# A change to a kernel

A Trainium2 kernel in Tile. Each change is traced through the code before it is run; then its result is given, and at the end why.

## The reference

~~~python
import math
import jax, jax.numpy as jnp
from jax import lax
import numpy as np
D_MODEL = 1024
BATCH = 1
SEQ = 512
DEPTH = 1
D_MIX = D_MODEL
D_A = D_MIX // 2
D_B = D_MIX // 2
BLK = 128
A_HEADS = 4
A_HD = D_A // A_HEADS
HEAD_DIM = 64
N_HEADS = D_B // HEAD_DIM
N_KV = 2
GQA = N_HEADS // N_KV
WINDOW = 128
NUM_BUCKETS = 32
MAX_DIST = 128
D_IN = 2 * D_A + D_B + 2 * N_KV * HEAD_DIM
N_GROUPS = 4
E_PER_GROUP = 8
N_EXPERTS = N_GROUPS * E_PER_GROUP
TOP_K = 2
D_FF_E = 256
PLE_DIM = 256
EPS = 1e-6
kernel_name = "hymba_gmlp_swa_hmoe_layer"
def rmsnorm(x, g):
    x32 = x.astype(jnp.float32)
    y = x32 * lax.rsqrt(jnp.mean(x32 * x32, axis=-1, keepdims=True) + EPS)
    return (y * g.astype(jnp.float32)).astype(x.dtype)
def layernorm(x, g, b):
    x32 = x.astype(jnp.float32)
    mu = jnp.mean(x32, axis=-1, keepdims=True)
    var = jnp.mean(jnp.square(x32 - mu), axis=-1, keepdims=True)
    y = (x32 - mu) * lax.rsqrt(var + EPS)
    return (y * g.astype(jnp.float32) + b.astype(jnp.float32)).astype(x.dtype)
def t5_bucket(rel):
    n = NUM_BUCKETS // 2
    max_exact = n // 2
    ret = jnp.where(rel > 0, n, 0)
    a = jnp.abs(rel)
    large = max_exact + (jnp.log(jnp.maximum(a, 1).astype(jnp.float32) / max_exact)
                         / math.log(MAX_DIST / max_exact) * (n - max_exact)).astype(jnp.int32)
    large = jnp.minimum(large, n - 1)
    return ret + jnp.where(a < max_exact, a, large)
def gmlp_group(u, v, ln_g, ln_b, w_s, b_s):
    B, S, _ = v.shape
    nc = S // BLK
    v = layernorm(v, ln_g, ln_b).reshape(B, nc, BLK, A_HEADS, A_HD)
    sv = jnp.einsum("hij,bcjhd->bcihd", w_s, v) + b_s.T[:, :, None]
    return u * sv.reshape(B, S, D_A)
def band(t):
    B, S = t.shape[:2]
    nb = S // BLK
    tp = jnp.pad(t, ((0, 0), (BLK, BLK), (0, 0), (0, 0)))
    tb = tp.reshape(B, nb + 2, BLK, N_KV, HEAD_DIM)
    return jnp.concatenate([tb[:, :-2], tb[:, 1:-1], tb[:, 2:]], axis=2)
def windowed_gqa(q, k, v, sink, bias_table):
    B, S, _ = q.shape
    nb = S // BLK
    q = q.reshape(B, nb, BLK, N_KV, GQA, HEAD_DIM)
    kb = band(k.reshape(B, S, N_KV, HEAD_DIM))
    vb = band(v.reshape(B, S, N_KV, HEAD_DIM))
    s = jnp.einsum("bnqkgd,bnjkd->bnkgqj", q, kb).astype(jnp.float32) * (HEAD_DIM ** -0.5)
    i = jnp.arange(BLK, dtype=jnp.int32)[:, None]
    j = jnp.arange(3 * BLK, dtype=jnp.int32)[None, :]
    rel = j - BLK - i
    bias = bias_table.astype(jnp.float32)[t5_bucket(rel)]
    bias = jnp.transpose(bias, (2, 0, 1)).reshape(N_KV, GQA, BLK, 3 * BLK)
    kpos = jnp.arange(nb, dtype=jnp.int32)[:, None, None] * BLK - BLK + j[None]
    valid = (jnp.abs(rel)[None] <= WINDOW) & (kpos >= 0) & (kpos < S)
    s = jnp.where(valid[None, :, None, None], s + bias, -1e30)
    sk = sink.astype(jnp.float32).reshape(N_KV, GQA, 1, 1)
    m = jnp.maximum(jnp.max(s, axis=-1, keepdims=True), sk)
    e = jnp.exp(s - m)
    denom = jnp.sum(e, axis=-1, keepdims=True) + jnp.exp(sk - m)
    pr = (e / denom).astype(vb.dtype)
    o = jnp.einsum("bnkgqj,bnjkd->bnqkgd", pr, vb)
    return o.reshape(B, S, N_HEADS * HEAD_DIM)
def hier_moe(xt, w_rg, b_rg, w_re, b_re, w_gate, w_up, w_down):
    T = xt.shape[0]
    rows = jnp.arange(T)
    pg = jax.nn.softmax((xt @ w_rg + b_rg).astype(jnp.float32), axis=-1)
    g_idx = jnp.argmax(pg, axis=-1)
    pg_top = pg[rows, g_idx]
    le = (xt @ w_re + b_re).astype(jnp.float32).reshape(T, N_GROUPS, E_PER_GROUP)
    pe = jax.nn.softmax(le[rows, g_idx], axis=-1)
    top_v, top_i = lax.top_k(pe, TOP_K)
    w = pg_top[:, None] * top_v / jnp.sum(top_v, axis=-1, keepdims=True)
    eidx = g_idx[:, None] * E_PER_GROUP + top_i
    comb = jnp.zeros((T, N_EXPERTS), jnp.float32).at[rows[:, None], eidx].add(w).astype(xt.dtype)
    y = jnp.zeros_like(xt)
    for e in range(N_EXPERTS):
        hdn = jax.nn.silu(xt @ w_gate[e]) * (xt @ w_up[e])
        y = y + comb[:, e:e + 1] * (hdn @ w_down[e])
    return y
def setup_inputs(seed: int = 0) -> dict:
    key = jax.random.key(seed)
    ks = jax.random.split(key, 32)
    def nrm(k, shape, scale):
        return jax.random.normal(k, shape, jnp.float32) * scale
    def gain(k, shape):
        return 1.0 + nrm(k, shape, 0.02)
    L = DEPTH
    return {
        "x": nrm(ks[0], (BATCH, SEQ, D_MODEL), 1.0),
        "p": nrm(ks[1], (DEPTH, BATCH, SEQ, PLE_DIM), 1.0),
        "rel_bias": nrm(ks[2], (NUM_BUCKETS, N_HEADS), 0.5),
        "g_mix": gain(ks[3], (L, D_MODEL)),
        "w_in": nrm(ks[4], (L, D_MODEL, D_IN), D_MODEL ** -0.5),
        "ln_v_g": gain(ks[5], (L, D_A)),
        "ln_v_b": nrm(ks[6], (L, D_A), 0.02),
        "w_spatial": nrm(ks[7], (L, A_HEADS, BLK, BLK), BLK ** -0.5),
        "b_spatial": 1.0 + nrm(ks[8], (L, A_HEADS, BLK), 0.1),
        "sink": nrm(ks[9], (L, N_HEADS), 0.5),
        "g_out_grp": gain(ks[10], (L, D_MIX)),
        "w_out": nrm(ks[11], (L, D_MIX, D_MODEL), D_MIX ** -0.5),
        "g_ffn": gain(ks[12], (L, D_MODEL)),
        "w_router_group": nrm(ks[13], (L, D_MODEL, N_GROUPS), D_MODEL ** -0.5),
        "b_router_group": nrm(ks[14], (L, N_GROUPS), 0.01),
        "w_router_expert": nrm(ks[15], (L, D_MODEL, N_EXPERTS), D_MODEL ** -0.5),
        "b_router_expert": nrm(ks[16], (L, N_EXPERTS), 0.01),
        "w_gate_e": nrm(ks[17], (L, N_EXPERTS, D_MODEL, D_FF_E), D_MODEL ** -0.5),
        "w_up_e": nrm(ks[18], (L, N_EXPERTS, D_MODEL, D_FF_E), D_MODEL ** -0.5),
        "w_down_e": nrm(ks[19], (L, N_EXPERTS, D_FF_E, D_MODEL), D_FF_E ** -0.5),
        "w_ple_proj": nrm(ks[20], (L, PLE_DIM, D_MODEL), PLE_DIM ** -0.5),
        "g_ple": gain(ks[21], (L, D_MODEL)),
        "w_ple_gate": nrm(ks[22], (L, D_MODEL, D_MODEL), D_MODEL ** -0.5),
        "b_ple_gate": nrm(ks[23], (L, D_MODEL), 0.02),
        "g_final": gain(ks[24], (D_MODEL,)),
    }
def reference(x, p, rel_bias, g_mix, w_in, ln_v_g, ln_v_b, w_spatial, b_spatial, sink,
              g_out_grp, w_out, g_ffn, w_router_group, b_router_group, w_router_expert,
              b_router_expert, w_gate_e, w_up_e, w_down_e, w_ple_proj, g_ple, w_ple_gate,
              b_ple_gate, g_final):
    B, S, D = x.shape
    h = x
    c0, c1, c2 = D_A, 2 * D_A, 2 * D_A + D_B
    c3 = c2 + N_KV * HEAD_DIM
    for i in range(DEPTH):
        a = rmsnorm(h, g_mix[i])
        z = a @ w_in[i]
        uv = jax.nn.gelu(z[..., :c1])
        y_a = gmlp_group(uv[..., :c0], uv[..., c0:c1], ln_v_g[i], ln_v_b[i],
                         w_spatial[i], b_spatial[i])
        y_b = windowed_gqa(z[..., c1:c2], z[..., c2:c3], z[..., c3:], sink[i], rel_bias)
        y = jnp.concatenate([rmsnorm(y_a, g_out_grp[i, :D_A]),
                             rmsnorm(y_b, g_out_grp[i, D_A:])], axis=-1)
        h = h + y @ w_out[i]
        m = rmsnorm(h, g_ffn[i]).reshape(B * S, D)
        h = h + hier_moe(m, w_router_group[i], b_router_group[i], w_router_expert[i],
                         b_router_expert[i], w_gate_e[i], w_up_e[i], w_down_e[i]).reshape(B, S, D)
        gate = jax.nn.sigmoid((h @ w_ple_gate[i] + b_ple_gate[i]).astype(jnp.float32)).astype(h.dtype)
        h = h + gate * rmsnorm(p[i] @ w_ple_proj[i], g_ple[i])
    return rmsnorm(h, g_final)
_drawn_inputs = setup_inputs
def setup_inputs(seed=0):
    import zlib
    import numpy as np
    out = dict(_drawn_inputs(seed))
    spreads = {}
    factors = {'ln_v_g': 19.358,
     'ln_v_b': 16.063,
     'sink': 8.0,
     'g_out_grp': 9.385,
     'b_router_group': 33.845,
     'b_router_expert': 23.592,
     'g_ple': 146.283,
     'b_ple_gate': 64.0,
     'g_final': 23.073,
     'b_spatial': 3.998,
     'g_ffn': 7.487}
    for name, (base, spread) in spreads.items():
        noise = np.random.default_rng([zlib.crc32(name.encode()), seed]).standard_normal(out[name].shape)
        drawn = base * np.exp(spread * noise) if base else spread * noise
        out[name] = __import__('jax').numpy.asarray(drawn.astype(out[name].dtype))
    for name, factor in factors.items():
        out[name] = (out[name] * factor).astype(out[name].dtype)
    return out
~~~

## The kernel

This version passes the check below. Parts that the changes do not touch are left out, as marked.

~~~python
import math
from contextlib import ExitStack
import numpy as np
import concourse.bass as bass
import concourse.tile as tile
from concourse import mybir
from concourse._compat import with_exitstack
F32 = mybir.dt.float32
F32R = mybir.dt.float32r
BF = mybir.dt.bfloat16
I32 = mybir.dt.int32
AF = mybir.ActivationFunctionType
# ... lines 13 to 20 stand in the diff
def f32(v):
    return v.bitcast(F32)
@with_exitstack
def layer(ctx, tc, I, out, dbg=None):
    nc = tc.nc
    V, S, G, T, Y = nc.vector, nc.scalar, nc.gpsimd, nc.tensor, nc.sync
    pool = ctx.enter_context(tc.tile_pool(name="sb", bufs=1))
    pp = ctx.enter_context(tc.tile_pool(name="ps", bufs=1, space=bass.MemoryType.PSUM))
    dr = ctx.enter_context(tc.tile_pool(name="dr", bufs=1, space=bass.MemoryType.DRAM))
    bank = [pp.tile([128, 512], F32, name=f"bank{i}") for i in range(8)]
    m_dr = dr.tile([512, 1024], F32, name="m_dr")
    h_dr = dr.tile([512, 1024], F32, name="h_dr")
    y_dr = dr.tile([2176, 1024], F32, name="y_dr")
    class Region:
        n = 0
        def __init__(self, place, dt=F32):
            Region.n += 1
            self.words = SIZE[place]
            self.t = pool.tile([128, self.words], dt, tag=place, name=f"{place}_{Region.n}")
            self.top = 0
        def __call__(self, n, *dims, dt=None):
            o = self.top
            self.top += n
            assert self.top <= self.words, (self.top, self.words)
            v = self.t[:, o:o + n]
            if dt is not None:
                v = v.bitcast(dt)
# ... lines 48 to 54 stand in the diff
    trif = cst[:, 384:512]
    onesf = cst[:, 512:640]
    rev32 = cst[:, 640:672]
    tokp1 = cst[:, 672:676]
    gmix = cst[:, 676:684]
    gout = cst[:, 684:692]
    bsT = cst[:, 692:696]
# ... lines 62 to 87 stand in the diff
        V.tensor_scalar(y.bitcast(I32), s.bitcast(I32), -0.5, 1597463007.0, op0=OP.mult, op1=OP.add)
        for _ in range(3):
            if n == 1:
                V.tensor_scalar(w, y, y, s, op0=OP.mult, op1=OP.mult)
            else:
                V.tensor_tensor(w, y, y, op=OP.mult)
                V.tensor_tensor(w, w, s, op=OP.mult)
            V.tensor_scalar(w, w, -0.5, 1.5, op0=OP.mult, op1=OP.add)
            V.tensor_tensor(y, y, w, op=OP.mult)
    def split(hi, lo, raw, g):
        S.activation(hi, raw, AF.Copy, scale=g)
        V.scalar_tensor_tensor(lo, raw, g, f32(hi), op0=OP.mult, op1=OP.subtract)
    def mm3(ps, lh, ll, rh, rl, first, last):
        T.matmul(ps, lh, rh, start=first, stop=False)
        T.matmul(ps, lh, rl, start=False, stop=False)
        T.matmul(ps, ll, rh, start=False, stop=last)
    S.dma_start(cst, I["cst"])
    S.dma_start(wr, I["wr"].rearrange("p (a b) -> p a b", a=8))
# ... lines 106 to 135 left out
        S.activation(r, r, AF.Square, accum_out=ss[:, t:t + 1])
    rsqrt(rst, ss, 4, 1.0 / 1024, st(4))
    V.tensor_scalar(rsth, rst, 0.5, None, op0=OP.mult)
# ... lines 139 to 142 left out
    fc, fd = Region("c"), Region("d")
# ... lines 144 to 159 left out
    V.tensor_tensor(k32, bank[4], rbc, op=OP.mult)
# ... lines 161 to 172 left out
        V.scalar_tensor_tensor(q_, bank[g], 0.125, rbc, op0=OP.mult, op1=OP.mult)
# ... lines 174 to 179 left out
    fa = Region("a")
# ... lines 181 to 244 left out
        S.activation(gtmp, ps, AF.Square, scale=r)
        G.tensor_scalar(gtmp, gtmp, 0.044715 * c, c, op0=OP.mult, op1=OP.add)
        V.scalar_tensor_tensor(gtmp, ps, r, gtmp, op0=OP.mult, op1=OP.mult)
        S.activation(gtmp, gtmp, AF.Tanh)
        S.activation(o, ps, AF.Copy, scale=rsth[:, t:t + 1])
        V.scalar_tensor_tensor(o, gtmp, 1.0, o, op0=OP.add, op1=OP.mult)
# ... lines 251 to 270 left out
        S.activation(v, u, AF.Square, accum_out=gl[:, 4:5])
# ... lines 272 to 304 left out
    fa, fc = Region("a"), Region("c")
    mt = [fa(1024), fa(1024)]
    gffn = fa(1024)
    mT = [fc(1024, 8, 128), fc(1024, 8, 128)]
    R = Region("d")
    S.dma_start(gffn, I["gffn"].to_broadcast([128, 1024]))
    lgT = R(128)
    lg = R(36)
    c4, G1, pen, eg = R(4), R(4), R(4), R(4)
    lm, sc = R(32), R(32)
    OH = R(4 * 48, dt=BF).rearrange("p (a b) -> p a b", a=4, b=96)
    E1 = R(64, dt=BF).rearrange("p (a b) -> p a b", a=4, b=32)
    E2 = R(64, dt=BF).rearrange("p (a b) -> p a b", a=4, b=32)
    KO = OH[:, :, 32:64]
    r1, r2, w1, w2, k1, k2, ps_ = (R(4) for _ in range(7))
    t1, t2, t3, t4, t5 = (R(4) for _ in range(5))
    RH = R(128, 2, 64)
# ... lines 322 to 327 stand in the diff
            c = slice(n * 512, n * 512 + 512)
            for k in range(4):
                mm3(bank[n], tok(ybh, t, k), tok(ybl, t, k), wbh[:, k, c], wbl_[k // 2][:, k % 2, c], k == 0, k == 3)
            V.scalar_tensor_tensor(h1[:, t, c], bank[n], rb[:, t:t + 1], h1[:, t, c], op0=OP.mult, op1=OP.add)
        rows = slice(t * 128, (t + 1) * 128)
        Y.dma_start(h_dr[rows, :], h1[:, t])
        m = mt[t % 2]
        S.activation(m, h1[:, t], AF.Square, accum_out=ssm[:, 0:1])
        rsqrt(ssm[:, 1:2], ssm[:, 0:1], 1, 1.0 / 1024, t5[:, 0:1])
        V.scalar_tensor_tensor(m, h1[:, t], ssm[:, 1:2], gffn, op0=OP.mult, op1=OP.mult)
        Y.dma_start(m_dr[rows, :], m)
        for i in range(8):
            T.transpose(bank[3 + i // 4][:, (i % 4) * 128:(i % 4 + 1) * 128], m[:, i * 128:(i + 1) * 128], ident)
        x = mT[t % 2]
        S.activation(flat(x[:, 0:4]), bank[3], AF.Copy)
        V.tensor_copy(flat(x[:, 4:8]), bank[4])
# ... lines 344 to 349 left out
    def route(t):
# ... lines 351 to 363 left out
        V.tensor_reduce(v1, lm, axis=AX.X, op=OP.max)
        V.scalar_tensor_tensor(sc, lm, v1, rev32, op0=OP.is_equal, op1=OP.mult)
        V.tensor_reduce(q1, sc, axis=AX.X, op=OP.max)
        V.tensor_scalar(E1[:, t], sc, q1, None, op0=OP.is_equal)
        V.scalar_tensor_tensor(lm, E1[:, t], -2e30, lm, op0=OP.mult, op1=OP.add)
        V.tensor_reduce(v2, lm, axis=AX.X, op=OP.max)
        V.scalar_tensor_tensor(sc, lm, v2, rev32, op0=OP.is_equal, op1=OP.mult)
        V.tensor_reduce(q2, sc, axis=AX.X, op=OP.max)
        V.tensor_scalar(E2[:, t], sc, q2, None, op0=OP.is_equal)
        V.tensor_tensor(d, v2, v1, op=OP.subtract)
# ... lines 374 to 384 left out
        T.matmul(c, tris, OH[:, t, 0:64], start=t == 0, stop=True)
        V.scalar_tensor_tensor(sc, E1[:, t], 1.0, c[:, 0:32], op0=OP.mult, op1=OP.mult, accum_out=k1[:, t:t + 1])
        V.scalar_tensor_tensor(sc, E2[:, t], 1.0, c[:, 0:32], op0=OP.mult, op1=OP.mult, accum_out=k2[:, t:t + 1])
        V.scalar_tensor_tensor(sc, KO[:, t], 1.0, c[:, 32:64], op0=OP.mult, op1=OP.mult, accum_out=ps_[:, t:t + 1])
        for i, (E, k, w) in enumerate(((E1, k1, w1), (E2, k2, w2))):
            V.tensor_scalar(lgT, iotaD, k[:, t:t + 1], None, op0=OP.is_equal)
            V.tensor_scalar(RH[:, i, 0:32], E[:, t], tokp1[:, t:t + 1], None, op0=OP.mult)
            V.tensor_scalar(RH[:, i, 32:64], E[:, t], w[:, t:t + 1], None, op0=OP.mult)
            T.matmul(bank[7][:64, 0:128], RH[:, i], lgT, start=t == 0 and i == 0, stop=t == 3 and i == 1,
# ... lines 394 to 397 left out
    V.tensor_copy(tblT[:64], bank[7][:64, 0:128])
    T.transpose(bank[7][:, 128:192], tblT[:64], ident[:64, :64])
    V.tensor_copy(tbl, bank[7][:, 128:192])
    for p, o in ((slice(0, 64), 0), (slice(64, 128), 1)):
        V.tensor_scalar(tblT[p, 0:16], tbl[p, o:32:2], 0.0, 4096.0, op0=OP.is_equal, op1=OP.mult)
# ... lines 403 to 604 stand in the diff
        comb = d0(128, 4, 32)
        col, ev = d0(4), d0(1)
# ... lines 607 to 613 stand in the diff
            Y.dma_start(xg[t % 2], m_dr[rows, :])
            for i in range(8):
                T.transpose(bank[i // 4][:, (i % 4) * 128:(i % 4 + 1) * 128], xg[t % 2][:, i * 128:(i + 1) * 128], ident)
            for i in range(2):
                V.tensor_copy(flat(x[:, t, 4 * i:4 * i + 4]), bank[i])
# ... lines 619 to 621 left out
        with tc.For_i(0, 32, 1):
            V.tensor_scalar(ei, ev, 128.0, tokp1[:, 0:1], op0=OP.mult, op1=OP.add)
            V.tensor_scalar(ei, ei, -1.0, None, op0=OP.add)
            G.indirect_dma_start(out=d2.t[:, :], out_offset=None, in_=I["we"].rearrange("e p f -> (e p) f"),
                                 in_offset=bass.IndirectOffsetOnAxis(ap=ei, axis=0))
            for t in range(4):
                V.scalar_tensor_tensor(lm, iota32, ev, comb[:, t], op0=OP.is_equal, op1=OP.mult,
                                       accum_out=col[:, t:t + 1])
                b = bank[2 + t % 2]
                for k in range(8):
                    T.matmul(b, x[:, t, k], gu[:, k], start=k == 0, stop=k == 7)
                S.activation(sg, b[:, 0:256], AF.Silu)
                V.tensor_tensor(sg, b[:, 256:512], sg, op=OP.mult)
                for i in range(2):
                    T.transpose(bank[4][:, i * 128:(i + 1) * 128], sg[:, i * 128:(i + 1) * 128], ident)
                V.tensor_copy(flat(hT), bank[4][:, 0:256])
                for n in range(2):
                    c = slice(n * 512, n * 512 + 512)
                    for k in range(2):
                        T.matmul(bank[5 + n], hT[:, k], dn[:, k, c], start=k == 0, stop=k == 1)
# ... lines 642 to 652 stand in the diff
def bucket(rel):
    n, exact = 16, 8
    a = np.abs(rel)
    large = exact - 1 + sum((a >= lo).astype(np.int64) for lo in (8, 12, 16, 23, 32, 46, 64, 91))
    return np.where(rel > 0, n, 0) + np.where(a < exact, a, large)
def lay_out(inputs):
# ... lines 659 to 661 left out
    x = np.asarray(inputs["x"])[0]
    a["x"] = c(x)
    w_in = np.asarray(inputs["w_in"])[0].reshape(8, 128, 1792).transpose(1, 0, 2)
    q = w_in[:, :, 1024:1536].reshape(128, 8, 2, 4, 64).transpose(0, 1, 3, 2, 4).reshape(128, 8, 512)
    a["xwq"] = c(np.concatenate([x.T.reshape(8, 128, 512).transpose(1, 0, 2), q, w_in[:, :, 1536:]], axis=2))
    a["wvu"] = c(np.concatenate([w_in[:, :, 512:1024], w_in[:, :, 0:512]], axis=2))
    a["lnrow"] = c(np.concatenate([np.asarray(inputs["ln_v_g"]), np.asarray(inputs["ln_v_b"])]))
    a["wst"] = c(np.asarray(inputs["w_spatial"])[0].transpose(2, 0, 1).reshape(128, 512))
    a["gffn"] = c(np.asarray(inputs["g_ffn"]))
    w_out = np.asarray(inputs["w_out"])[0]
    wa = w_out[:512].reshape(4, 128, 1024)
    wb = w_out[512:].reshape(2, 4, 64, 1024).transpose(1, 0, 2, 3).reshape(4, 128, 1024)
    a["wo"] = c(np.concatenate([wa, wb]).transpose(1, 0, 2))
    gg = np.asarray(inputs["g_out_grp"])[0]
    ga = gg[:512].reshape(4, 128)
    gb = gg[512:].reshape(2, 4, 64).transpose(1, 0, 2).reshape(4, 128)
    i = np.arange(128)[:, None]
    rel = np.arange(384)[None, :] - 128 - i
    b = np.asarray(inputs["rel_bias"])[bucket(rel)].transpose(0, 2, 1)
    a["bias"] = c(np.where(np.abs(rel)[:, None, :] <= 128, b, f(-1e30)).reshape(128, 3072))
    wr = np.concatenate([np.asarray(inputs["w_router_group"])[0], np.asarray(inputs["w_router_expert"])[0]], axis=1)
    a["wr"] = c(wr.reshape(8, 128, 36).transpose(1, 0, 2).reshape(128, 288))
    we = np.empty((32, 128, 6144), f)
    gu = we[:, :, :4096].reshape(32, 128, 8, 512)
    gu[..., :256] = np.asarray(inputs["w_gate_e"])[0].reshape(32, 8, 128, 256).transpose(0, 2, 1, 3)
    gu[..., 256:] = np.asarray(inputs["w_up_e"])[0].reshape(32, 8, 128, 256).transpose(0, 2, 1, 3)
    we[:, :, :4096] = gu.reshape(32, 128, 4096)
    we[:, :, 4096:] = np.asarray(inputs["w_down_e"])[0].reshape(32, 2, 128, 1024).transpose(0, 2, 1, 3).reshape(32, 128, 2048)
    a["we"] = we
# ... lines 691 to 697 stand in the diff
    cols = [
        np.eye(128, dtype=f),
        full(np.tile(np.arange(64, dtype=f), 2)),
        full(np.arange(128, dtype=f)),
        (t[:, None] < t[None, :]).astype(f),
        np.ones((128, 128), f),
        full(32 - np.arange(32, dtype=f)),
        (t[:, None] + 128 * np.arange(4)[None, :] + 1).astype(f),
        np.asarray(inputs["g_mix"])[0].reshape(8, 128).T,
        np.concatenate([ga, gb]).T,
        np.asarray(inputs["b_spatial"])[0].T,
# ... lines 709 to 717 stand in the diff
def build(arrays, dbg=None):
    import concourse.bacc as bacc
    nc = bacc.Bacc("TRN2", target_bir_lowering=False, num_devices=1)
    I = {n: nc.dram_tensor(f"in_{n}", a.shape, mybir.dt.from_np(a.dtype), kind="ExternalInput").ap() for n, a in arrays.items()}
    out = nc.dram_tensor("out_0", (512, 1024), F32, kind="ExternalOutput").ap()
    d = {n: nc.dram_tensor(f"dbg_{n}", s, F32, kind="ExternalOutput").ap() for n, s in (dbg or {}).items()}
    with tile.TileContext(nc) as tc:
        layer(tc, I, out, d)
    return nc
def kernel(**inputs):
    from concourse.bass_utils import run_bass_kernel_spmd as run
    arrays = lay_out(inputs)
    nc = build(arrays)
    r = run(nc, [{f"in_{n}": a for n, a in arrays.items()}], core_ids=[0])
    return r.results[0]["out_0"].reshape(1, 512, 1024)
~~~

## The check

Each version is built for the chip and then run in the instruction-level simulator with its race detector on. The run must end, and the outputs must be finite and agree with the reference within bounds. A version can fail by a data race, a semaphore race, a deadlock, NaN or inf, wrong values, a read of memory that it has not written, or a refusal by the build. The simulator fills memory that was never written with NaN and refuses most reads of bytes that still belong to an earlier tile. Tile gives a tile its slot at its first write; tiles of one tag take their slots in the order in which the code first writes them, while other ready work may be reordered; a deadlock over slots is found when the kernel is built.

## Change 1, to the kernel above

~~~diff
--- before.py
+++ after.py
@@ -13,8 +13,10 @@
 OP = mybir.AluOpType
 AX = mybir.AxisListType
 EPS = 1e-6
-TEST = False
-DONE = (6, 10, 13, 15)
+TEST = 0
+DONE = (3, 6, 9, 10, 11, 13)
+P_IN = (3, 3, 6, 6, 8, 8, 11, 12)
+P_AT = (5, 6, 8, 9, 10, 11, 13, 14)
 SIZE = dict(a=3072, b=2048, c=2048, d=1024, **{f"s{i}": 6144 for i in range(7)})
 def flat(v):
     return v.rearrange("p a b -> p (a b)")
@@ -48,7 +50,7 @@
             if len(dims) == 2:
                 v = v.rearrange("p (a b) -> p a b", a=dims[0], b=dims[1])
             return v
-    cst = pool.tile([128, 784], F32, name="cst")
+    cst = pool.tile([128, 792], F32, name="cst")
     ident = cst[:, 0:128]
     iotaD = cst[:, 128:256]
     iota128 = cst[:, 256:384]
@@ -62,26 +64,30 @@
     rbias = cst[:, 696:732]
     sinkb = cst[:, 732:740]
     rev4 = cst[:, 740:744]
-    iota4 = cst[:, 744:748]
-    iota32 = cst[:, 748:780]
+    iota32 = cst[:, 744:776]
+    first9 = cst[:, 776:785]
+    half = cst[:, 785:786]
+    pmod = cst[:, 786:787]
     wr = pool.tile([128, 8, 36], F32, name="wr")
     tris = pool.tile([128, 128], BF, name="tris")
     oness = pool.tile([128, 128], BF, name="oness")
-    small = pool.tile([128, 160], F32, name="small")
+    small = pool.tile([128, 200], F32, name="small")
     gtmp = pool.tile([128, 512], F32, name="gtmp")
     idx = small[:, 0:16].bitcast(I32)
     wcol = small[:, 16:32]
-    fidx = small[:, 32:44].bitcast(I32)
-    jidx = small[:, 44:45].bitcast(I32)
-    widx = small[:, 45:46].bitcast(I32)
-    jw = small[:, 46:47]
-    bad = small[:, 47:48].bitcast(I32)
-    fst = small[:, 48:56]
-    stq = [56]
+    fidx = small[:, 32:56].bitcast(I32)
+    jidx = small[:, 56:57].bitcast(I32)
+    widx = small[:, 57:58].bitcast(I32)
+    jw = small[:, 58:59]
+    bad = small[:, 59:60].bitcast(I32)
+    late = small[:, 60:61].bitcast(I32)
+    fst = small[:, 64:72]
+    place_ = small[:, 72:96]
+    stq = [96]
     def st(n=1):
         o = stq[0]
         stq[0] += n
-        assert stq[0] <= 160
+        assert stq[0] <= 200
         return small[:, o:o + n]
     def rsqrt(y, s, n, c, w):
         V.tensor_scalar(s, s, c, EPS, op0=OP.mult, op1=OP.add)
@@ -322,6 +328,8 @@
     tbl = R(64)
     TT = R(96)
     tblT = lgT
+    RX, VR = R(8, 2, 4), R(12, 3, 4)
+    th, c8, R24 = R(36, 4, 9), R(32, 4, 8), R(24, 3, 8)
     ssm = st(2)
     def project(t):
         for n in range(2):
@@ -403,202 +411,367 @@
         V.scalar_tensor_tensor(idx[p], tblT[p, 0:16], -1.0, tbl[p, o:32:2], op0=OP.add, op1=OP.add)
         V.tensor_copy(wcol[p], tbl[p, 32 + o:64:2])
     def tables():
+        oh = gtmp.rearrange("p (a b) -> p a b", a=4, b=128)
+        e4 = gtmp[:, 0:128].rearrange("p (a b) -> p a b", a=4, b=32)
         for s in range(4):
-            T.matmul(bank[2][:, 0:96], oness, OH[:, s, :], start=s == 0, stop=s == 3)
-        V.tensor_copy(TT, bank[2][:, 0:96])
+            T.matmul(bank[7][:, 0:96], oness, OH[:, s, :], start=s == 0, stop=s == 3)
+        V.tensor_copy(TT, bank[7][:, 0:96])
         over = sc
         V.tensor_scalar(over, TT[:, 0:32], 64.5, None, op0=OP.is_gt)
         V.scalar_tensor_tensor(lm, over, 1.0, iota32, op0=OP.mult, op1=OP.mult, accum_out=t1[:, 0:1])
         V.tensor_scalar(t1[:, 0:1], t1[:, 0:1], 31.0, 128.0, op0=OP.min, op1=OP.mult)
         V.tensor_scalar(widx, t1[:, 0:1], tokp1[:, 0:1], -1.0, op0=OP.add, op1=OP.add)
+        yield
         for i, (E, k, w) in enumerate(((E1, k1, w1), (E2, k2, w2))):
             V.tensor_scalar(t3, k, -64.0, None, op0=OP.add)
+            V.tensor_tensor(e4, E, over[:, None, :].to_broadcast([128, 4, 32]), op=OP.mult)
+            V.tensor_reduce(t1, e4, axis=AX.X, op=OP.add)
+            V.tensor_tensor(RX[:, 0], tokp1, t1, op=OP.mult)
+            V.tensor_tensor(RX[:, 1], w, t1, op=OP.mult)
+            V.tensor_tensor(oh, iota128[:, None, :].to_broadcast([128, 4, 128]),
+                            t3[:, :, None].to_broadcast([128, 4, 128]), op=OP.is_equal)
             for t in range(4):
-                V.scalar_tensor_tensor(lm, E[:, t], 1.0, over, op0=OP.mult, op1=OP.mult, accum_out=t1[:, 1:2])
-                V.tensor_scalar(RH[:, i, 0:1], tokp1[:, t:t + 1], t1[:, 1:2], None, op0=OP.mult)
-                V.tensor_scalar(RH[:, i, 1:2], w[:, t:t + 1], t1[:, 1:2], None, op0=OP.mult)
-                V.tensor_scalar(lgT, iota128, t3[:, t:t + 1], None, op0=OP.is_equal)
-                T.matmul(bank[7][:2, 256:384], RH[:, i, 0:2], lgT, start=i == 0 and t == 0, stop=i == 1 and t == 3,
+                T.matmul(bank[7][:2, 256:384], RX[:, 0:2, t], oh[:, t], start=i == 0 and t == 0, stop=i == 1 and t == 3,
                          skip_group_check=True)
+            yield
         V.tensor_copy(tblT[:2], bank[7][:2, 256:384])
         T.transpose(bank[7][:, 384:386], tblT[:2], ident[:2, :2])
         V.tensor_copy(t1[:, 0:2], bank[7][:, 384:386])
         V.tensor_scalar(t1[:, 2:3], t1[:, 0:1], 0.0, 4096.0, op0=OP.is_equal, op1=OP.mult)
         V.scalar_tensor_tensor(jidx, t1[:, 2:3], -1.0, t1[:, 0:1], op0=OP.add, op1=OP.add)
         V.tensor_copy(jw, t1[:, 1:2])
-        for r, k in ((r1, k1), (r2, k2)):
-            V.tensor_scalar(r, r, -64.0, 2176.0, op0=OP.mult, op1=OP.add)
+        yield
+        V.tensor_copy(VR[:, 0], tokp1)
+        for i, (r_, k) in enumerate(((r1, k1), (r2, k2))):
+            r = VR[:, 1 + i]
+            V.tensor_scalar(r, r_, -64.0, 2176.0, op0=OP.mult, op1=OP.add)
             V.tensor_scalar(t1, r, -1.0, -64.0, op0=OP.mult, op1=OP.add)
             V.scalar_tensor_tensor(t1, k, 63.5, t1, op0=OP.is_gt, op1=OP.mult)
             V.tensor_tensor(r, r, k, op=OP.add)
             V.tensor_tensor(r, r, t1, op=OP.add)
             V.tensor_scalar(r, r, 2175.0, None, op0=OP.min)
+        yield
+        V.tensor_tensor(e4, KO, TT[:, None, 64:96].to_broadcast([128, 4, 32]), op=OP.mult)
+        V.tensor_reduce(t2, e4, axis=AX.X, op=OP.add)
+        V.tensor_tensor(ps_, ps_, t2, op=OP.add)
+        V.tensor_tensor(th, first9[:, None, :].to_broadcast([128, 4, 9]),
+                        ps_[:, :, None].to_broadcast([128, 4, 9]), op=OP.is_le)
+        V.tensor_reduce(t2, th, axis=AX.X, op=OP.add)
+        V.tensor_tensor(c8, th[:, :, 0:8], th[:, :, 1:9], op=OP.subtract)
+        V.scalar_tensor_tensor(t2, t2, -64.0, ps_, op0=OP.mult, op1=OP.add)
+        V.tensor_scalar(t2, t2, 64.0, None, op0=OP.add)
+        V.tensor_tensor(oh, iotaD[:, None, :].to_broadcast([128, 4, 128]),
+                        t2[:, :, None].to_broadcast([128, 4, 128]), op=OP.is_equal)
+        yield
         for t in range(4):
-            V.scalar_tensor_tensor(lm, KO[:, t], 1.0, TT[:, 64:96], op0=OP.mult, op1=OP.mult, accum_out=t2[:, t:t + 1])
-        V.tensor_tensor(ps_, ps_, t2, op=OP.add)
-        V.tensor_scalar(t1, ps_, 127.5, None, op0=OP.is_gt)
-        V.scalar_tensor_tensor(t1, ps_, 255.5, t1, op0=OP.is_gt, op1=OP.add)
-        V.scalar_tensor_tensor(t1, ps_, 383.5, t1, op0=OP.is_gt, op1=OP.add)
-        V.scalar_tensor_tensor(t2, t1, -128.0, ps_, op0=OP.mult, op1=OP.add)
-        for t in range(4):
-            V.tensor_scalar(c4, iota4, t1[:, t:t + 1], None, op0=OP.is_equal)
-            V.tensor_scalar(RH[:, 0, 0:4], c4, tokp1[:, t:t + 1], None, op0=OP.mult)
-            V.tensor_scalar(RH[:, 0, 4:8], c4, r1[:, t:t + 1], None, op0=OP.mult)
-            V.tensor_scalar(RH[:, 0, 8:12], c4, r2[:, t:t + 1], None, op0=OP.mult)
-            V.tensor_scalar(lgT, iota128, t2[:, t:t + 1], None, op0=OP.is_equal)
-            T.matmul(bank[7][:12, 0:128], RH[:, 0, 0:12], lgT, start=t == 0, stop=t == 3)
-        V.tensor_copy(tblT[:12], bank[7][:12, 0:128])
-        T.transpose(bank[7][:, 128:140], tblT[:12], ident[:12, :12])
-        V.tensor_scalar(fidx[:, 0:4], bank[7][:, 128:132], -1.0, None, op0=OP.add)
-        V.tensor_copy(fidx[:, 4:12], bank[7][:, 132:140])
+            V.tensor_tensor(R24, c8[:, t, None, :].to_broadcast([128, 3, 8]),
+                            VR[:, :, t:t + 1].to_broadcast([128, 3, 8]), op=OP.mult)
+            T.matmul(bank[7][:24, 0:128], flat(R24), oh[:, t], start=t == 0, stop=t == 3)
+            yield
+        V.tensor_copy(tblT[:24], bank[7][:24, 0:128])
+        T.transpose(bank[7][:, 128:152], tblT[:24], ident[:24, :24])
+        V.tensor_copy(place_, bank[7][:, 128:152])
+        V.tensor_scalar(t3[:, 0:1], half, -2.0, None, op0=OP.add)
+        V.tensor_scalar(fidx[:, 0:8], place_[:, 0:8], 2.0, t3[:, 0:1], op0=OP.mult, op1=OP.add)
+        V.tensor_scalar(fidx[:, 8:24], place_[:, 8:24], 2.0, half, op0=OP.mult, op1=OP.add)
+        yield
         V.tensor_reduce(t1[:, 0:1], over, axis=AX.X, op=OP.add)
         V.tensor_scalar(t1[:, 0:1], t1[:, 0:1], 1.5, None, op0=OP.is_gt)
         V.tensor_reduce(t1[:, 1:2], TT[:, 0:32], axis=AX.X, op=OP.max)
-        V.scalar_tensor_tensor(t1[:, 0:1], t1[:, 1:2], 192.5, t1[:, 0:1], op0=OP.is_gt, op1=OP.add)
-        for b in range(3):
+        V.scalar_tensor_tensor(bad, t1[:, 1:2], 192.5, t1[:, 0:1], op0=OP.is_gt, op1=OP.add)
+        if TEST == 1:
+            V.tensor_scalar(bad, bad, 1.0, None, op0=OP.add)
+        V.memset(t1[:, 0:1], 0.0 if TEST < 2 else 1.0)
+        for b in range(6):
             e = 64 + 2 * DONE[b] + 2
-            V.scalar_tensor_tensor(t1[:, 0:1], TT[:, e:e + 1], 128.0 * (b + 1) - 0.5, t1[:, 0:1],
+            V.scalar_tensor_tensor(t1[:, 0:1], TT[:, e:e + 1], 64.0 * (b + 1) - 0.5, t1[:, 0:1],
                                    op0=OP.is_lt, op1=OP.add)
-        if TEST:
-            V.tensor_scalar(t1[:, 0:1], t1[:, 0:1], 1.0, None, op0=OP.add)
-        V.tensor_copy(bad, t1[:, 0:1])
+        V.tensor_copy(late, t1[:, 0:1])
+    jobs = [(2 * i, 2 * i + 1) for i in range(4)] + [("extra",)] + [(2 * i, 2 * i + 1) for i in range(4, 16)]
+    nj = len(jobs)
+    order = [e for j in jobs for e in j]
+    seats = ["s0", "s1", "s2", "s3", "s4", "s6", "s5"]
+    place = {e: seats[i] if i < 7 else seats[(i - 7) % 4] for i, e in enumerate(order)}
+    after = {e: next((x for x in order[i + 1:] if place[x] == place[e]), None) for i, e in enumerate(order)}
     fa, fc, fb = Region("a"), Region("c"), Region("b")
     xg = [fa(1024), fa(1024)]
     sg, hT = fa(256), fa(256, 2, 128)
-    xT = [fc(1024, 8, 128), fc(1024, 8, 128)]
+    xT, sel, sT = fc(1024, 8, 128), [fc(128) for _ in range(2)], fc(128)
     yo = [fb(1024), fb(1024)]
-    first = [0, 1, 2, 3, 4, 6, 5]
-    ring = [0, 1, 2, 3]
-    order = list(range(10)) + ["extra"] + list(range(10, 32))
-    place = {e: f"s{first[i] if i < 7 else ring[(i - 7) % 4]}" for i, e in enumerate(order)}
-    WE = {}
-    def load_expert(e):
-        r = Region(place[e])
-        WE[e] = r(4096, 8, 512), r(2048, 2, 1024)
-        w = r.t[:, :]
+    WE, seated = {}, {}
+    def seat(p):
+        if p not in seated:
+            seated[p] = Region(p)
+        seated[p].top = 0
+        return seated[p]
+    def load_expert(e, part, cuts=1, cut=0):
+        if part == 0 and cut == 0:
+            r = seat(place[e])
+            WE[e] = r(4096, 8, 512), r(2048, 2, 1024), r.t
+        w = WE[e][2]
         if e == "extra":
-            G.indirect_dma_start(out=w, out_offset=None, in_=I["we"].rearrange("e p f -> (e p) f"),
-                                 in_offset=bass.IndirectOffsetOnAxis(ap=widx[:, 0:1], axis=0))
-        else:
-            Y.dma_start(w, I["we"][e])
+            if part == 1:
+                G.indirect_dma_start(out=w[:, :], out_offset=None, in_=I["we"].rearrange("e p f -> (e p) f"),
+                                     in_offset=bass.IndirectOffsetOnAxis(ap=widx[:, 0:1], axis=0))
+            return
+        a, n = (0, 4096 // cuts) if part == 0 else (4096, 2048 // cuts)
+        a += cut * n
+        Y.dma_start(w[:, a:a + n], I["we"][e, :, a:a + n])
+    def load_after(j, part):
+        x = [after[e] for e in jobs[j] if after[e] is not None]
+        cuts = 2 if x == [30, 31] else 1
+        for c in range(cuts):
+            for e in x:
+                load_expert(e, part, cuts, c)
     def gather_rows(dst, src, ix, bound):
         return G.indirect_dma_start(out=dst, out_offset=None, in_=src,
                                     in_offset=bass.IndirectOffsetOnAxis(ap=ix, axis=0),
                                     bounds_check=bound, oob_is_err=False)
-    jobs = [(2 * i, 2 * i + 1) for i in range(5)] + [("extra",)] + [(2 * i, 2 * i + 1) for i in range(5, 16)]
-    def experts(j):
-        pair = jobs[j]
-        q = j % 2
-        lone = len(pair) == 1
-        ix = jidx if lone else idx[:, pair[0] // 2:pair[0] // 2 + 1]
-        wc = jw if lone else wcol[:, pair[0] // 2:pair[0] // 2 + 1]
-        gather_rows(xg[q], m_dr[:, :], ix, 511)
+    def slots(j):
+        e = jobs[j][0]
+        return (jidx, jw) if e == "extra" else (idx[:, e // 2:e // 2 + 1], wcol[:, e // 2:e // 2 + 1])
+    def tokens_in(j):
+        gather_rows(xg[j % 2], m_dr[:, :], slots(j)[0], 511)
+    def tokens_T(j):
         for i in range(8):
-            T.transpose(bank[i // 4][:, (i % 4) * 128:(i % 4 + 1) * 128], xg[q][:, i * 128:(i + 1) * 128], ident)
-        S.activation(flat(xT[q][:, 0:4]), bank[0], AF.Copy)
-        V.tensor_copy(flat(xT[q][:, 4:8]), bank[1])
-        W = [WE[e] for e in pair]
-        rows = [slice(0, 128)] if lone else [slice(0, 64), slice(64, 128)]
-        gu = bank[2 + q]
+            T.transpose(bank[i // 4][:, (i % 4) * 128:(i % 4 + 1) * 128], xg[j % 2][:, i * 128:(i + 1) * 128], ident)
+    def tokens_T2():
+        S.activation(flat(xT[:, 0:4]), bank[0], AF.Copy)
+        V.tensor_copy(flat(xT[:, 4:8]), bank[1])
+    def rows_of(j):
+        return [slice(0, 128)] if len(jobs[j]) == 1 else [slice(0, 64), slice(64, 128)]
+    def gate_up(j):
         for k in range(8):
-            for (w, _), r in zip(W, rows):
-                T.matmul(gu[r, :], xT[q][:, k, r], w[:, k, :], start=k == 0, stop=k == 7)
-        S.activation(sg, gu[:, 0:256], AF.Silu)
-        V.tensor_tensor(sg, gu[:, 256:512], sg, op=OP.mult)
+            for e, r in zip(jobs[j], rows_of(j)):
+                T.matmul(bank[2][r, :], xT[:, k, r], WE[e][0][:, k, :], start=k == 0, stop=k == 7)
+    def hidden():
+        S.activation(sg, bank[2][:, 0:256], AF.Silu)
+        V.tensor_tensor(sg, bank[2][:, 256:512], sg, op=OP.mult)
+    def hidden_T():
         for i in range(2):
             T.transpose(bank[4][:, i * 128:(i + 1) * 128], sg[:, i * 128:(i + 1) * 128], ident)
         V.tensor_copy(flat(hT), bank[4][:, 0:256])
-        for n in range(2):
-            c = slice(n * 512, n * 512 + 512)
-            for k in range(2):
-                for (_, w), r in zip(W, rows):
-                    T.matmul(bank[5 + n][r, :], hT[:, k, r], w[:, k, c], start=k == 0, stop=k == 1)
-        S.activation(yo[q][:, 0:512], bank[5], AF.Copy, scale=wc)
-        V.tensor_scalar(yo[q][:, 512:1024], bank[6], wc, None, op0=OP.mult)
-        r0 = 0 if lone else 128 + 64 * pair[0]
-        Y.dma_start(y_dr[r0:r0 + 128, :], yo[q])
+    def down(j, n):
+        for k in range(2):
+            for e, r in zip(jobs[j], rows_of(j)):
+                T.matmul(bank[5 + n][r, :], hT[:, k, r], WE[e][1][:, k, n * 512:n * 512 + 512], start=k == 0, stop=k == 1)
+    def scaled(j):
+        wc = slots(j)[1]
+        S.activation(yo[j % 2][:, 0:512], bank[5], AF.Copy, scale=wc)
+        V.tensor_scalar(yo[j % 2][:, 512:1024], bank[6], wc, None, op0=OP.mult)
+    def rows_out(j):
+        e = jobs[j][0]
+        r0 = 0 if e == "extra" else 128 + 64 * e
+        Y.dma_start(y_dr[r0:r0 + 128, :], yo[j % 2])
     L = {}
-    def load_last():
-        p0, p1, p2 = Region("s4"), Region("s6"), Region("s5")
-        L["wg"] = [p0(6144, 6, 1024), p1(2048, 2, 1024)]
-        L["wp"] = p1(2048, 2, 1024)
-        L["pg"], L["pT"] = p1(256), p1(256, 2, 128)
-        L["bpl"] = p1(1024)
-        L["gfin"] = [p1(512), fa(512)]
-        for n in ("fx", "fy", "fz", "fple", "gple"):
-            L[n] = p2(1024)
-        L["fT"] = p2(1024, 8, 128)
-        Y.dma_start(L["wg"][0], I["wg"][:, 0:6])
-        Y.dma_start(L["wg"][1], I["wg"][:, 6:8])
-        Y.dma_start(L["wp"], I["wp"])
-        S.dma_start(L["bpl"], I["rows"][0:1, :].to_broadcast([128, 1024]))
-        S.dma_start(L["gple"], I["rows"][1:2, :].to_broadcast([128, 1024]))
-        for n in range(2):
-            S.dma_start(L["gfin"][n], I["rows"][2:3, n * 512:n * 512 + 512].to_broadcast([128, 512]))
-    def finish(b):
-        fx, fy, fz, pg = (L[n] for n in ("fx", "fy", "fz", "pg"))
-        tk = fidx[:, b:b + 1]
-        gather_rows(fx, h_dr[:, :], tk, 511)
-        gather_rows(pg, I["p"], tk, 511)
-        n = 128 * (DONE[b] + 2)
-        gather_rows(fy, y_dr[0:n, :], fidx[:, 4 + b:5 + b], n - 1)
-        gather_rows(fz, y_dr[0:n, :], fidx[:, 8 + b:9 + b], n - 1)
+    def load_last(i):
+        if i == 0:
+            p0, p1 = seat("s4"), seat("s6")
+            L["wg"] = [p0(6144, 6, 1024), p1(2048, 2, 1024)]
+            L["wp"] = p1(2048, 2, 1024)
+            rows = p1(1536)
+            L["bpl"], L["gple"], L["gfin"] = rows[:, 0:512], rows[:, 512:1024], rows[:, 1024:1536]
+            L["fT"] = p1(512, 8, 64)
+            for n in range(2):
+                Y.dma_start(rows[64 * n:64 * n + 64], I["rows"][n:n + 1, :].to_broadcast([64, 1536]))
+            Y.dma_start(L["wp"], I["wp"])
+            Y.dma_start(L["wg"][0], I["wg"][:, 0:6])
+            Y.dma_start(L["wg"][1], I["wg"][:, 6:8])
+        else:
+            p2 = seat("s5")
+            L["fx"], L["fy"] = ([p2(512) for _ in range(3)] for _ in range(2))
+            L["fz"] = [p2(512), p2(512), fc(512)]
+            L["fple"] = [p2(512), p2(512), p2(512), fa(512)]
+            L["pg"] = [p2(128), p2(128)]
+            L["pT"], L["pair"] = p2(128, 2, 64), p2(128)
+            for n in ("fx", "fy", "fz", "pg"):
+                for v in L[n]:
+                    G.memset(v, 0.0)
+            V.tensor_scalar(L["pair"], iotaD, pmod, None, op0=OP.is_equal)
+    halves = lambda v: v.rearrange("t (n f) -> (t n) f", n=2)
+    def p_in(b):
+        gather_rows(L["pg"][b % 2], halves(I["p"]), fidx[:, b:b + 1], 1023)
+    def f_in(b, n):
+        q = b % 3
+        ix = [fidx[:, i * 8 + b:i * 8 + b + 1] for i in range(3)]
+        if b >= 6:
+            for v in ("fy", "fz"):
+                G.memset(L[v][q], 0.0)
+        gather_rows(L["fx"][q], halves(h_dr[:, :]), ix[0], 1023)
+        gather_rows(L["fy"][q], halves(y_dr[0:n, :]), ix[1], 2 * n - 1)
+        gather_rows(L["fz"][q], halves(y_dr[0:n, :]), ix[2], 2 * n - 1)
+    def f_out(b):
+        G.indirect_dma_start(out=halves(out), out_offset=bass.IndirectOffsetOnAxis(ap=fidx[:, b:b + 1], axis=0),
+                             in_=L["fz" if TEST else "fy"][b % 3], in_offset=None)
+    def selection(b):
+        for i in range(2):
+            V.tensor_scalar(t3[:, i:i + 1], place_[:, 8 + 8 * i + b:9 + 8 * i + b], -2048.0, None, op0=OP.add)
+        V.tensor_scalar(sT, iota128, t3[:, 0:1], None, op0=OP.is_equal)
+        V.scalar_tensor_tensor(sT, iota128, t3[:, 1:2], sT, op0=OP.is_equal, op1=OP.add)
+        T.transpose(bank[4][:, 256:384], sT, ident)
+        V.tensor_copy(sel[b - 6], bank[4][:, 256:384])
+    def p_T(b):
+        T.transpose(bank[4][:, 256:384], L["pg"][b % 2], ident)
+        V.tensor_copy(flat(L["pT"]), bank[4][:, 256:384])
+    def p_proj(b):
+        for k in range(2):
+            for n in range(2):
+                T.matmul(bank[7][64 * n:64 * n + 64, :], L["pT"][:, k], L["wp"][:, k, n * 512:n * 512 + 512],
+                         start=k == 0, stop=k == 1)
+        S.activation(L["fple"][b % 4], bank[7], AF.Square, accum_out=fst[:, 0:1])
+    def total(o, v):
+        T.matmul(bank[4][:, 384:385], L["pair"], v, start=True, stop=True)
+        V.tensor_copy(o, bank[4][:, 384:385])
+    def p_norm(b):
+        total(fst[:, 1:2], fst[:, 0:1])
+        rsqrt(fst[:, 2:3], fst[:, 1:2], 1, 1.0 / 1024, fst[:, 3:4])
+        V.scalar_tensor_tensor(L["fple"][b % 4], bank[7], fst[:, 2:3], L["gple"], op0=OP.mult, op1=OP.mult)
+    def f_add(b):
+        fx, fy, fz = (L[n][b % 3] for n in ("fx", "fy", "fz"))
         V.tensor_tensor(fx, fx, fy, op=OP.add)
         V.tensor_tensor(fx, fx, fz, op=OP.add)
-        finish_rows()
-        G.indirect_dma_start(out=out, out_offset=bass.IndirectOffsetOnAxis(ap=tk, axis=0),
-                             in_=fz if TEST else fy, in_offset=None)
-    def finish_rows():
-        fx, fy, fz, pg, pT, wp, wg = (L[n] for n in ("fx", "fy", "fz", "pg", "pT", "wp", "wg"))
-        fple, gple, fT, bpl, gfin = (L[n] for n in ("fple", "gple", "fT", "bpl", "gfin"))
-        for i in range(2):
-            T.transpose(bank[4][:, 256 + i * 128:384 + i * 128], pg[:, i * 128:(i + 1) * 128], ident)
-        V.tensor_copy(flat(pT), bank[4][:, 256:512])
+    def f_sel(b):
         for n in range(2):
-            c = slice(n * 512, n * 512 + 512)
-            for k in range(2):
-                T.matmul(bank[7], pT[:, k], wp[:, k, c], start=k == 0, stop=k == 1)
-            S.activation(fple[:, c], bank[7], AF.Copy)
-        S.activation(fy, fple, AF.Square, accum_out=fst[:, 0:1])
-        rsqrt(fst[:, 1:2], fst[:, 0:1], 1, 1.0 / 1024, fst[:, 2:3])
-        V.scalar_tensor_tensor(fple, fple, fst[:, 1:2], gple, op0=OP.mult, op1=OP.mult)
-        for i in range(8):
-            T.transpose(bank[i // 4][:, (i % 4) * 128:(i % 4 + 1) * 128], fx[:, i * 128:(i + 1) * 128], ident)
-        S.activation(flat(fT[:, 0:4]), bank[0], AF.Copy)
-        V.tensor_copy(flat(fT[:, 4:8]), bank[1])
-        for n in range(2):
-            c = slice(n * 512, n * 512 + 512)
-            for k in range(8):
-                w = wg[0][:, k] if k < 6 else wg[1][:, k - 6]
-                T.matmul(bank[7], fT[:, k], w[:, c], start=k == 0, stop=k == 7)
-            V.tensor_tensor(fz[:, c], bank[7], bpl[:, c], op=OP.add)
-            S.activation(fz[:, c], fz[:, c], AF.Sigmoid)
-            V.tensor_tensor(fz[:, c], fz[:, c], fple[:, c], op=OP.mult)
-            V.tensor_tensor(fx[:, c], fx[:, c], fz[:, c], op=OP.add)
-        S.activation(fy, fx, AF.Square, accum_out=fst[:, 3:4])
-        rsqrt(fst[:, 4:5], fst[:, 3:4], 1, 1.0 / 1024, fst[:, 2:3])
-        for n in range(2):
-            c = slice(n * 512, n * 512 + 512)
-            V.scalar_tensor_tensor(fy[:, c], fx[:, c], fst[:, 4:5], gfin[n], op0=OP.mult, op1=OP.mult)
+            T.matmul(bank[1][64 * n:64 * n + 64, :], sel[b - 6][:, 0:64], yo[(nj - 1) % 2][:, n * 512:n * 512 + 512],
+                     start=True, stop=True)
+        fx = L["fx"][b % 3]
+        V.tensor_tensor(fx, fx, bank[1], op=OP.add)
+    def f_T(b):
+        for i in range(4):
+            T.transpose(bank[0][:, 128 * i:128 * i + 128], L["fx"][b % 3][:, i * 128:(i + 1) * 128], ident)
+    def f_T2():
+        fT = flat(L["fT"])
+        S.activation(fT[:, 0:256], bank[0][:, 0:256], AF.Copy)
+        V.tensor_copy(fT[:, 256:512], bank[0][:, 256:512])
+    def f_gate(b, g=3):
+        for k in range(8):
+            w = L["wg"][0][:, k] if k < 6 else L["wg"][1][:, k - 6]
+            for n in range(2):
+                T.matmul(bank[g][64 * n:64 * n + 64, :], L["fT"][:, 2 * (k % 4) + k // 4], w[:, n * 512:n * 512 + 512],
+                         start=k == 0, stop=k == 7)
+    def f_post(b, g=3):
+        q = b % 3
+        fx, fz, fple = L["fx"][q], L["fz"][q], L["fple"][b % 4]
+        V.tensor_tensor(fz, bank[g], L["bpl"], op=OP.add)
+        S.activation(fz, fz, AF.Sigmoid)
+        V.tensor_tensor(fz, fz, fple, op=OP.mult)
+        V.tensor_tensor(fx, fx, fz, op=OP.add)
+        S.activation(fz, fx, AF.Square, accum_out=fst[:, 4:5])
+    def f_norm(b):
+        q = b % 3
+        total(fst[:, 5:6], fst[:, 4:5])
+        rsqrt(fst[:, 6:7], fst[:, 5:6], 1, 1.0 / 1024, fst[:, 7:8])
+        V.scalar_tensor_tensor(L["fy"][q], L["fx"][q], fst[:, 6:7], L["gfin"], op0=OP.mult, op1=OP.mult)
     for e in order[:7]:
-        load_expert(e)
+        load_expert(e, 0)
+        load_expert(e, 1)
     G.memset(xg[0], 0.0)
     G.memset(xg[1], 0.0)
-    at = 7
+    jobof = lambda p: p + (p >= 4)
+    fetch = [max(4, jobof(d)) for d in DONE] + [15, 15]
+    work = [f + 2 for f in fetch[:6]]
+    rows_n = [128 + 128 * (d + 1) for d in DONE] + [2048] * 2
+    pwork = P_AT
     with tc.manual_schedule():
-        for j in range(len(jobs)):
-            experts(j)
-            if j == 0:
-                tables()
+        tokens_in(0)
+        tokens_in(1)
+        tokens_T(0)
+        tokens_T2()
+        fill = tables()
+        norm = None
+        for j in range(nj):
+            b = work.index(j) if j in work else None
+            p = pwork.index(j) if j in pwork else None
+            if p is not None:
+                p_T(p)
+                if p + 2 < 8:
+                    p_in(p + 2)
+            if b is not None:
+                f_add(b)
+            gate_up(j)
+            load_after(j, 0)
+            if j + 2 < nj:
+                tokens_in(j + 2)
+            hidden()
+            if j + 1 < nj:
+                tokens_T(j + 1)
+                tokens_T2()
+            hidden_T()
+            if p is not None:
+                p_proj(p)
+            down(j, 0)
+            if b is not None:
+                f_T(b)
+                f_T2()
+            down(j, 1)
+            scaled(j)
+            if j < nj - 1:
+                rows_out(j)
+            next(fill, None)
+            load_after(j, 1)
+            if norm is not None:
+                f_norm(norm)
+                f_out(norm)
+                norm = None
+            if p is not None:
+                p_norm(p)
+            if b is not None:
+                f_gate(b)
+                f_post(b)
+                norm = b
+            for _ in range(2):
+                next(fill, None)
+            if j in (2, 3):
+                load_last(j - 2)
             if j == 3:
-                load_last()
-            while at < len(order) and at < 7 + sum(len(p) for p in jobs[:j + 1]) - 2 * (j >= 2) - (j >= 3):
-                load_expert(order[at])
-                at += 1
-            for b in range(3):
-                if j == DONE[b] + 1:
-                    finish(b)
-        finish(3)
+                p_in(0)
+                p_in(1)
+            for c in range(8):
+                if fetch[c] == j:
+                    f_in(c, rows_n[c])
+            if j == 14:
+                selection(6)
+                selection(7)
+        if norm is not None:
+            f_norm(norm)
+            f_out(norm)
+        f_add(6)
+        f_sel(6)
+        f_T(6)
+        f_T2()
+        f_add(7)
+        f_sel(7)
+        f_gate(6, 3)
+        f_T(7)
+        f_post(6, 3)
+        f_T2()
+        f_gate(7, 7)
+        f_norm(6)
+        f_out(6)
+        f_post(7, 7)
+        f_norm(7)
+        f_out(7)
+    def again():
+        rows_out(nj - 1)
+        for b in range(8):
+            p_in(b)
+            f_in(b, 2176)
+            f_add(b)
+            finish(b)
+            G.indirect_dma_start(out=halves(out), out_offset=bass.IndirectOffsetOnAxis(ap=fidx[:, b:b + 1], axis=0),
+                                 in_=L["fz" if TEST == 1 else "fy"][b % 3], in_offset=None)
+    def finish(b):
+        p_T(b)
+        p_proj(b)
+        p_norm(b)
+        f_T(b)
+        f_T2()
+        f_gate(b)
+        f_post(b)
+        f_norm(b)
+    flag2 = nc.values_load(late[0:1, 0:1], min_val=0, max_val=16)
+    with tc.If(flag2 > 0):
+        again()
     def dense():
         d0, d1, d2 = Region("s0"), Region("s1"), Region("s2")
         x = d0(4096, 4, 1024).rearrange("p a (b c) -> p a b c", b=8, c=128)
@@ -607,7 +780,6 @@
         ei = d0(1, dt=I32)
         acc = d1(4096, 4, 1024)
         gu, dn = d2(4096, 8, 512), d2(2048, 2, 1024)
-        fx, fy, pg = (L[n] for n in ("fx", "fy", "pg"))
         for t in range(4):
             rows = slice(t * 128, (t + 1) * 128)
             Y.dma_start(acc[:, t], h_dr[rows, :])
@@ -642,11 +814,16 @@
                     V.scalar_tensor_tensor(acc[:, t, c], bank[5 + n], col[:, t:t + 1], acc[:, t, c], op0=OP.mult, op1=OP.add)
             V.tensor_scalar(ev, ev, 1.0, None, op0=OP.add)
         for t in range(4):
-            rows = slice(t * 128, (t + 1) * 128)
-            Y.dma_start(pg, I["p"][rows, :])
-            V.tensor_copy(fx, acc[:, t])
-            finish_rows()
-            Y.dma_start(out[rows, :], fy)
+            Y.dma_start(h_dr[t * 128:(t + 1) * 128, :], acc[:, t])
+        for b in range(8):
+            q, r = b % 3, slice(64 * b, 64 * b + 64)
+            for n in range(2):
+                p = slice(64 * n, 64 * n + 64)
+                Y.dma_start(L["fx"][q][p], h_dr[r, n * 512:n * 512 + 512])
+                Y.dma_start(L["pg"][b % 2][p], I["p"][r, n * 128:n * 128 + 128])
+            finish(b)
+            for n in range(2):
+                Y.dma_start(out[r, n * 512:n * 512 + 512], L["fy"][q][64 * n:64 * n + 64])
     flag = nc.values_load(bad[0:1, 0:1], min_val=0, max_val=16)
     with tc.If(flag > 0):
         dense()
@@ -691,7 +868,8 @@
     a["wg"] = c(np.asarray(inputs["w_ple_gate"])[0].reshape(8, 128, 1024).transpose(1, 0, 2))
     a["wp"] = c(np.asarray(inputs["w_ple_proj"])[0].reshape(2, 128, 1024).transpose(1, 0, 2))
     a["p"] = c(np.asarray(inputs["p"])[0, 0])
-    a["rows"] = c(np.stack([np.asarray(inputs["b_ple_gate"])[0], np.asarray(inputs["g_ple"])[0], np.asarray(inputs["g_final"])]))
+    rows = np.stack([np.asarray(inputs["b_ple_gate"])[0], np.asarray(inputs["g_ple"])[0], np.asarray(inputs["g_final"])])
+    a["rows"] = c(rows.reshape(3, 2, 512).transpose(1, 0, 2).reshape(2, 1536))
     rb = np.concatenate([np.asarray(inputs["b_router_group"])[0], np.asarray(inputs["b_router_expert"])[0]])
     t = np.arange(128)
     full = lambda v: np.broadcast_to(v, (128, len(v)))
@@ -709,9 +887,11 @@
         full(rb),
         full(np.asarray(inputs["sink"])[0]),
         full(4 - np.arange(4, dtype=f)),
-        full(np.arange(4, dtype=f)),
         full(np.arange(32, dtype=f)),
-        np.zeros((128, 4), f),
+        full(64 * np.arange(9, dtype=f)),
+        (t[:, None] >= 64).astype(f),
+        (t[:, None] % 64).astype(f),
+        np.zeros((128, 5), f),
     ]
     a["cst"] = c(np.concatenate(cols, axis=1))
     return a
~~~

### Trace

1. The diff, in order.
- Constants: `DONE` has six entries and `P_AT` eight. `cst` is 792 wide and gains `first9`, `half`, `pmod`. `small` is 200 wide, `fidx` has 24 columns, and `late` and `place_` are new.
- Region d: `RX, VR, th, c8, R24`.
- `tables()` becomes a generator using bank 7 and `gtmp`, and makes eight 64-token blocks.
- Loader: `seat`, weights in two parts, `jobs` with extra at index 4.
- `experts` is split into pieces using banks 0, 1, 2, 4, 5, 6. The finish work uses banks 0, 1, 3, 4, 7.
- `load_last` puts new layouts in s4, s6, s5, a, c.
- The schedule loop, tail, `again()` under `late`, and dense's tail.
- Host: `rows` as (2,1536) and new `cst` columns.

2. Do the regions fit their asserts?
- d: 128+36+16+64+192+64+64+28+20+128+64+96 = 900, plus 8+12+36+32+24 = 1012 of 1024.
- a: 2048+256+256 = 2560, plus `fple[3]` 512 = 3072, exact.
- c: 1024+256+128+512 = 1920 of 2048.
- s6: 2048+2048+1536+512 = 6144.
- s5: 3072 (fx, fy) + 1024 + 1536 + 256 + 128 + 128 = 6144.
- `cst`: 744+32+9+1+1+5 = 792, which matches the host list.
- `small`: `st` keeps 104 words (96 to 200).
All fit.

3. Are expert weights overwritten early? `order` begins 0,1,2,3,4,5,6 on s0,s1,s2,s3,s4,s6,s5; then 7→s0, extra→s1, 8→s2, 9→s3, 10→s0. Job 0 runs `gate_up(0)`, then `load_after(0, 0)` writes words 0..4095 of s0 for expert 7. The down words follow after `down(0,1)` in `load_after(0, 1)`. Extra writes all of s1, only in part 1. `seat` keeps one tile per tag, so Tile sees each overlap as a WAR on the same tile. Job 6 (10,11) frees s0/s1 for 14 and 15. The last pair, 30 and 31, is cut in two, at 2048 and 1024 words, covering all 6144. Experts 4 and 5 end at job 2, where `load_last(0)` takes s4 and s6. Expert 6 ends at job 3, where `load_last(1)` takes s5. No new tile is needed, so no slot cycle arises here.

4. Are table results made before use? The yields cut `tables` into 12 segments: widx; two halves; jidx; VR; th/oh; four matmuls; fidx; flags. Each job takes three `next` calls. Segment 1 runs in job 0 before `load_after(0, 1)` reads `widx`. Segment 4 runs in job 1, and `tokens_in(4)` reads `jidx` in job 2. Segments 10 to 12 run in job 3, before `p_in(0)` reads `fidx`. Does the bank 7 group for `[:24, 0:128]`, open from segment 7 to 10, meet another writer? The first `p_proj` is at job 5, so no. The `[:2, 256:384]` group, segments 2 and 3, has bank 7 to itself as well.

5. Are the indices right? Take `ps_` = 130: `first9 <= 130` holds for 0, 64, 128, so the count is 3; `c8` is one-hot at block 2; t2 = 130-192+64 = 2. `iotaD` repeats 0..63, so partitions 2 and 66 get the token. `fidx` = 2(tok+1)-2+half, the half-row number. `halves` on [512,1024] gives [1024,512], bound 1023. For y, 2·row+half against 2n-1. Expert `r` = 2176-64(32-e) = 128+64e, as before. All agree.

6. Are y rows written before gathers? `fetch` = 4,7,10,11,12,14,15,15 and `work` = 6,9,12,13,14,16. Block 0 gathers n = 128+128·4 = 640 rows after `rows_out(4)`: the extra rows and pairs 0 to 3. Block 5 has n = 1920, pair 13 at job 14. Blocks 6 and 7 have n = 2048, pair 14 at job 15. Pair 15 goes through `sel` from `yo[0]` (16%2), rows 2048..2175; `fy` and `fz` are zeroed first, so skipped gathers add 0. Tokens that finish late raise `late` through TT prefix counts (e = 72 for DONE 3, 92 for 13), and `again()` rewrites the output.

7. Do rotating buffers hold? fx/fy/fz, three deep: block 3 fetched at 11 onto slot 0, whose block 0 left at job 7. Block 4 at 12 on slot 1, block 1 left at 10. Block 5 at 14 on slot 2, block 2 left at 13. Block 6 at 15, block 3 left at 14. Block 7 at 15, block 4's `f_out` is earlier in job 15. `fple`, four deep: block 6 at 13 against block 2's post at 12; block 7 at 14 against block 3's at 13. `pg`: `p_T(p)` precedes `p_in(p+2)`. Each order is program order on tracked tiles.

8. First reads of memory never written? `fx` is filled by a gather of a token for every partition. `fy`, `fz`, `pg` are memset in `load_last(1)`; `xg` is memset; `pair` is written there; `fst` columns are written first, by accumulators, the copies in `total` and `rsqrt` outputs. In dense, `fx` and `pg` are loaded by both halves of p. Nothing is left open.

9. Is the half-row arithmetic right? `p_T` gives column n·64+slot, so `pT[:, n]` is feature chunk n. `f_T` chunk i, half n sits at 2i+n; feature k = 4n+i is read at `2 * (k % 4) + k // 4`; correct. Outputs land at partitions 64n for columns 512n. `rows` holds bias, g_ple, g_final per half; it matches. `total` with `pair` adds p and p±64. `f_sel` contracts 128 rows into 64 slots. Right.

10. PSUM. Groups n=0 and 1 are interleaved with `start=k == 0` in one bank. The Trainium skill's PSUM page says first_mm clears only the quadrants written, and partitions 0–63 and 64–127 are separate quadrants. In bank 4, each transpose or matmul of `hidden_T`, `p_T`, `selection` and `total` is finished by itself, so clearing bits destroys no partial sum. `f_sel` uses bank 1 after the last `tokens_T2` at job 15. Cross-engine reads of a bank are serialised by Tile.

11. Legality. In the changed code GpSimd does memsets in SBUF and DMAs only. VectorE ops take at most one PSUM tensor. `tensor_scalar` with an immediate then a pointer also occurs in `ei`. fp32 pairs match in matmuls; BF `E` and `KO` feed fp32 outputs. Broadcast views with `None` are ordinary indexing.

12. Fallbacks. `dense` takes s0..s2, disjoint from L's s4, s5, s6; `finish` reads L, whose tiles live. h_dr is rewritten, then read with a tracked dependency. The riskiest new access is the gather of y rows for blocks 6 and 7 while pair 15 is still absent; `selection`, the memsets and `rows_n` of 2048 close it. The forecast is a pass, with residual doubt about builder details.

Verdict before the run: it passes the check (chance of passing: 77 in 100).

### Result

The version passed the check.

## Why change 1 passed

A near version produced NaN or inf:

~~~text
NonfiniteError: y_dr_73 has 20480 nan elements, 31.25% of the runs that the gather moves
~~~

From that version to this one (the hunks that bear on the fault; 10 others are left out):

~~~diff
--- before.py
+++ after.py
@@ -580,12 +580,12 @@
         else:
             p2 = seat("s5")
-            for n in ("fx", "fy", "fz"):
-                L[n] = [p2(512), p2(512)]
-            L["fple"] = [p2(512) for _ in range(4)]
+            L["fx"], L["fy"] = ([p2(512) for _ in range(3)] for _ in range(2))
+            L["fz"] = [p2(512), p2(512), fc(512)]
+            L["fple"] = [p2(512), p2(512), p2(512), fa(512)]
             L["pg"] = [p2(128), p2(128)]
-            L["pT"], L["pair"], L["sT"] = p2(128, 2, 64), p2(128), p2(128)
+            L["pT"], L["pair"] = p2(128, 2, 64), p2(128)
             for n in ("fx", "fy", "fz", "pg"):
-                for q in range(2):
-                    G.memset(L[n][q], 0.0)
+                for v in L[n]:
+                    G.memset(v, 0.0)
             V.tensor_scalar(L["pair"], iotaD, pmod, None, op0=OP.is_equal)
     halves = lambda v: v.rearrange("t (n f) -> (t n) f", n=2)
@@ -593,5 +593,5 @@
         gather_rows(L["pg"][b % 2], halves(I["p"]), fidx[:, b:b + 1], 1023)
     def f_in(b, n):
-        q = b % 2
+        q = b % 3
         ix = [fidx[:, i * 8 + b:i * 8 + b + 1] for i in range(3)]
         if b >= 6:
@@ -669,8 +669,7 @@
     G.memset(xg[1], 0.0)
     jobof = lambda p: p + (p >= 4)
-    fetch = [max(4, jobof(d)) for d in DONE] + [14, 15]
+    fetch = [max(4, jobof(d)) for d in DONE] + [15, 15]
     work = [f + 2 for f in fetch[:6]]
     rows_n = [128 + 128 * (d + 1) for d in DONE] + [2048] * 2
-    pfetch = P_IN
     pwork = P_AT
     with tc.manual_schedule():
~~~

The fragile place is the early gather of `y_dr` for blocks 6 and 7, taken before every expert pair has stored its rows. `rows_n` lets both read rows 0 to 2047. Pair 14 writes rows 1920 to 2047, and since "extra" sits at index 4, pair 14 is job 15. `fetch = [max(4, jobof(d)) for d in DONE] + [15, 15]` puts both gathers after `rows_out(15)`. Rows from 2048 up are skipped by the bound and added through `f_sel`.

The near version had `+ [14, 15]`. Block 6 then gathered after job 14, when rows reached only 1919, with the same bound. The message fits: 20480 / 0.3125 = 65536 = 128 runs of 512, so 40 half-rows, most likely 20 tokens of block 6 routed to experts 28 and 29.

The rule is the check's: memory never written holds NaN.

The third buffer covers another hazard. With `b % 2`, block 7 fetched at job 15 would overwrite block 5, whose work is at job 16. With `b % 3` they use slots 1 and 2. That overwrite was not run separately.

On a chip. No chip run of this version is shown, and a pass in the simulator leaves that open.

The trace in hindsight. The forecast was right. Step 6 decided it: it set `n = 2048` beside "pair 14 at job 15" and both fetches at 15, and step 7 checked the three slots. Step 12 names the right access but lists `selection`, the memsets and `rows_n`; the `[15, 15]` that orders the gather stands only in step 6. Step 5's "as before" for `128+64e` rests on left-out routing lines. The result settles the doubt about builder details for this build. Whether `again()` or `dense()` ran is not shown.

To carry over. When a gather is moved ahead of the last stores to its source, compare its bound with the highest row stored by that job, counting any extra job that shifts the indices, and then check that its buffer's former block has finished.
